# A change to a kernel

A Trainium2 kernel in raw Bass. Each change is traced through the code before it is run; then its result is given, and at the end why.

## The inputs

From the reference program:

~~~python
D_MODEL = 1024
BATCH = 1
SEQ = 512
DEPTH = 1
DEC_BATCH = 8
DEC_SEQ = 1
PAST_LEN = 4096
PAGE_SIZE = 128
W_CONF = D_MODEL // 2
CONF_K = 31
POOL_WINDOWS = (2, 4, 8, 16)
N_POOL_GROUPS = 4
W_POOL = D_MODEL // 2
POOL_GW = W_POOL // N_POOL_GROUPS
POOL_OUT_GW = D_MODEL // N_POOL_GROUPS
POOL_BUF = 15
W_SC = D_MODEL // 2
SC_K = 3
N_BRANCH = 3
SPLIT_SIZES = (W_CONF, W_CONF, W_POOL, W_SC, W_SC, W_SC, D_MODEL, D_MODEL, D_MODEL)
D_IN = 2 * W_CONF + W_POOL + 3 * W_SC + N_BRANCH * D_MODEL
N_GROUPS = 4
EXP_PER_GROUP = 4
N_EXPERTS = N_GROUPS * EXP_PER_GROUP
TOP_K_INNER = 2
D_FF_EXPERT = D_MODEL // 2
EPS = 1e-6
kernel_name = "hybrid_conv_pool_shortconv_hmoe_step"
~~~

The reference program's inputs, by name, type and shape:

~~~text
x_prompt: float32 [1, 512, 1024]
x_sample: float32 [8, 1, 1024]
state_conf: float32 [1, 8, 30, 512]
state_pool: float32 [1, 8, 15, 512]
state_sconv: float32 [1, 8, 2, 512]
c_prompt: float32 [1, 1024]
c_sample: float32 [8, 1024]
w_ada: float32 [1, 1024, 6144]
b_ada: float32 [1, 6144]
norm1_g: float32 [1, 1024]
norm2_g: float32 [1, 1024]
final_g: float32 [1024]
w_in: float32 [1, 1024, 6144]
conf_dw: float32 [1, 31, 512]
conf_dw_b: float32 [1, 512]
conf_ln_g: float32 [1, 512]
conf_ln_b: float32 [1, 512]
conf_pw: float32 [1, 512, 1024]
pool_w: float32 [1, 4, 128, 256]
pool_scale: float32 [1, 1024]
sc_dw: float32 [1, 3, 512]
sc_out: float32 [1, 512, 1024]
w_o: float32 [1, 1024, 1024]
router_g: float32 [1, 1024, 4]
router_g_b: float32 [1, 4]
router_e: float32 [1, 1024, 16]
router_e_b: float32 [1, 16]
exp_w1: float32 [1, 16, 1024, 512]
exp_w3: float32 [1, 16, 1024, 512]
exp_w2: float32 [1, 16, 512, 1024]
~~~

## The kernel

This version passes the check below. Parts that the changes do not touch are left out, as marked.

~~~python
from contextlib import ExitStack
import numpy as np
import concourse.bass as bass
from concourse import mybir
ALU = mybir.AluOpType
ACT = mybir.ActivationFunctionType
AX = mybir.AxisListType
F32 = mybir.dt.float32
F32R = mybir.dt.float32r
BF16 = mybir.dt.bfloat16
I32 = mybir.dt.int32
P = 128
D = 1024
KD = D // P
NP = 512
ND = 8
NT = NP + ND
HT = NT // 2
NTILE = NP // P + 1
W = D // 2
KW = W // P
# ... lines 22 to 28 left out
NE = NG * EG
FF = D // 2
KF = FF // P
EPS = 1e-6
COLS = 512
G_ADA = 6 * D // COLS
G_IN = DIN // COLS
# ... lines 36 to 49 left out
N_MIX = 4 * len(ITEMS)
N_APART = 2
C_LO = 32
N_WO = N_MIX + 9
N_EXP = N_WO + 8
MAX_TILES = NE + 2 * NT // P
LISTED = MAX_TILES + 1
CHOICES = 2 * NTILE
NR = NG + NE
END_EARLY = (0, 4)
END_ORDER = (0, 1, 4, 2, 3)
END_BANK = (6, 2, 0, 4, 6)
MERGE_ORDER = (4, 5, 6, 7, 0, 1, 2, 3)
# ... lines 63 to 65 left out
def trunk_step(nc, x_prompt, x_sample, state_conf, state_pool, state_sconv, c_prompt, c_sample, w_ada,
# ... lines 67 to 70 left out
    h2_dram = nc.dram_tensor("h2_rows", [NT, D], F32, kind="Internal").ap()
    y_dram = nc.dram_tensor("expert_rows", [MAX_TILES * P, D], F32, kind="Internal").ap()
    ctx = ExitStack()
    with ctx:
        def sb(name, shape, dt=F32):
            return ctx.enter_context(nc.sbuf_tensor(name, shape, dt))
        def sem(name):
            return ctx.enter_context(nc.semaphore(name))
# ... lines 79 to 81 left out
        hT_hi = sb("hT_hi", [P, KD, NT], F32R)
        hT_lo = sb("hT_lo", [P, KD, NT], F32R)
        region_a = sb("region_a", [P, 3 * KD * NT])
# ... lines 85 to 89 left out
        cT = sb("cT", [P, KD, C_LO + 16], F32R)
        fold = sb("fold", [C_LO + 16, ND + 1])
# ... lines 92 to 94 left out
        ones_w = sb("ones_w", [P, P])
        before = sb("before", [P, P], BF16)
# ... lines 97 to 101 left out
        c_pad = small[:, 0:16 * KD].rearrange("p (k s) -> p k s", k=KD)
# ... lines 103 to 116 left out
        ps = ctx.enter_context(nc.psum_tensor("ps", [P, 8, 512], F32))
# ... lines 118 to 160 left out
        gates = carve(region_a, 0, 3 * KD, NT)
        x1 = carve(region_a, 0, NTILE, D)
        bvec = carve(region_a, 5120, 5, D)
        G2, FG, G1, SH2, SC2 = range(5)
        sc2_dec = carve(region_a, 10240, D)
        n2b = carve(region_a, 11264, D)
        more_raw = [region_a[:, at:at + QUARTER] for at in range(7168, 12288, QUARTER)]
        mod = region_b[0:C_LO + 16, 0:2 * D]
        xnT = carve(region_b, 4280, KD, NP)
        nat_place = [region_b[:, at:at + QUARTER] for at in (2048, 3072, 8376, 9400, 10424, 11448, 12472)]
        nat_place.append(region_a[:, 9728:9728 + QUARTER])
        UA, UB, UC = CK - 1 + NT, PB + NT, SK - 1 + NT
        ua = carve(region_b, 0, KW, UA)
        va = carve(region_b, 2200, KW, NT)
        ub = carve(region_b, 4280, KW, UB)
        pooled = carve(region_b, 6420, KW, NT)
        uc = carve(region_b, 8500, KW, UC)
        sbr = carve(region_b, 10588, KW, NT)
        squares = carve(region_b, 0, KW, NT)
        rstdT = carve(region_b, 4280, NT)
# ... lines 181 to 201 left out
        xgT_hi, xgT_lo = (t[:, :, 0:P] for t in (hT_hi, hT_lo))
        actT_hi, actT_lo = (t[:, 0:KF, P:2 * P] for t in (hT_hi, hT_lo))
        first_hi, first_lo = (t[:, :, 2 * P:3 * P] for t in (hT_hi, hT_lo))
        tmp_a = sb("tmp_a", [P, UB])
        tmp_b = sb("tmp_b", [P, UB])
        sig = pooled[:, 2:4, :]
        rcount = sb("rcount", [P, 16])
        begun = carve(tmp_a, 0, CHOICES, LISTED + 1)
        in_tile = carve(tmp_a, 260, CHOICES * LISTED // 2).bitcast(BF16).rearrange("p (c m) -> p c m", m=LISTED)
        tile_parts = carve(tmp_b, 0, CHOICES * LISTED).bitcast(BF16).rearrange("p (c a m) -> p c a m", a=2, m=LISTED)
        tile_start = carve(tmp_b, 260, LISTED + 1)
# ... lines 213 to 244 left out
        ld_dec = sem("ld_dec")
        m_hi_done = sem("m_hi_done")
        m_lo_done = sem("m_lo_done")
# ... lines 248 to 261 left out
        z_done = sem("z_done")
        set_free = [sem(f"set_free{m}") for m in range(4)]
        z_dve = sem("z_dve")
        pads_ready = sem("pads_ready")
        conv_ready = sem("conv_ready")
        sq_ready = sem("sq_ready")
        centred = sem("centred")
        branch_b = sem("branch_b")
        branch_c = sem("branch_c")
        normed = sem("normed")
        branch_a = sem("branch_a")
        sbr_hi_done = sem("sbr_hi_done")
        sbr_lo_done = sem("sbr_lo_done")
        va_hi_done = sem("va_hi_done")
        va_lo_done = sem("va_lo_done")
        mix_done = sem("mix_done")
        tail_ready = sem("tail_ready")
# ... lines 279 to 284 stand in the diff
        h2T_done = sem("h2T_done")
        h2T_ready = sem("h2T_ready")
        logit_done = sem("logit_done")
        logits_ready = sem("logits_ready")
        diff_ready = sem("diff_ready")
        exp_ready = sem("exp_ready")
        onehot_ready = sem("onehot_ready")
        onehots_ready = sem("onehots_ready")
        count_done = sem("count_done")
        slots_ready = sem("slots_ready")
        first_marked = sem("first_marked")
        first_found = sem("first_found")
        first_half_hi = sem("first_half_hi")
        first_half_lo = sem("first_half_lo")
        first_half_turned = sem("first_half_turned")
        tokens_marked = sem("tokens_marked")
        tokens_found = sem("tokens_found")
# ... lines 302 to 324 left out
        gap_prepared = sem("gap_prepared")
# ... lines 326 to 331 left out
        dve_step = sem("dve_step")
# ... lines 333 to 363 left out
        def rows(i):
            return P if i < NP // P else ND
# ... lines 366 to 394 left out
        def _(sp):
# ... lines 396 to 403 left out
            def quarter(n):
                kind, g = ITEMS[n // 4]
                k = 2 * (n % 4)
                load(n, 2, (ada_v if kind == "a" else in_v)[:, k:k + 2, g * COLS:(g + 1) * COLS])
            def native(h):
                g, k = h // 4, 2 * (h % 4)
                sp.dma_start(nat_place[h].rearrange("p (k n) -> p k n", k=2), ada_v[:, k:k + 2, g * COLS:(g + 1) * COLS]).then_inc(nat_ready[h], 16)
# ... lines 411 to 413 left out
            for i in range(NP // P):
# ... lines 415 to 443 left out
            for b, w in enumerate((sc_out, conf_pw)):
# ... lines 445 to 449 left out
            for h in range(2):
                for q in range(4):
                    n = N_WO + 4 * h + q
                    free(n)
                    k = MERGE_ORDER[2 * q]
                    load(n, 2, wo_v[:, k:k + 2, h * COLS:(h + 1) * COLS])
# ... lines 456 to 476 left out
            def where_fresh(loads, c, wx, at, j, flags):
                fresh = sp.value_load(fresh_flags[0:1, flags, at], min_val=0, max_val=1)
                e = expert_of(at)
                with sp.If(fresh != 0):
                    loads(c, wx, e, j)
                with sp.If(fresh == 0):
                    for q in range(4):
                        turn_free(c + q, j)
                        _, ready, _ = raw_place(N_EXP + c + q)
                        sp.dma_start(kept_mark[0:1, c + q:c + q + 1], table[0:1, 0:1]).then_inc(ready, 16)
            def expert_of(at):
                return sp.value_load(tile_expert[0:1, at], min_val=0, max_val=NE - 1)
            def gap_load(h):
                g, q = G_ADA - 1 - h // 4, 2 * (h % 4)
                sp.dma_start(gap_place[h].rearrange("p (k n) -> p k n", k=2), ada_v[:, q:q + 2, g * COLS:(g + 1) * COLS]).then_inc(nat_ready[h], 16)
            sp.wait_ge(ld_dec, 16 * 3)
            sp.wait_ge(m_lo_done, KD)
# ... lines 494 to 500 stand in the diff
            gap_load(5)
            gap_load(6)
            gap_load(7)
            sp.wait_ge(table_ready, 6)
            last = sp.value_load(table[0:1, 1:2], min_val=NE - 1, max_val=MAX_TILES - 1)
            before_last = sp.value_load(table[0:1, 2:3], min_val=NE - 2, max_val=MAX_TILES - 2)
            sp.wait_ge(xg_ready, 16)
            sp.wait_ge(gap_used, 4 * G_GAP)
            up_weights(8, exp_w1, expert_of(slice(1, 2)), None)
            sp.dma_start(g2_bias, b_ada[0, 5 * D:6 * D].partition_broadcast(ND + 1)).then_inc(ld_mod, 16)
            sp.wait_ge(second_begun, 1)
            with sp.Fori(1, last) as j:
                where_fresh(up_weights, 0, exp_w3, bass.ds(j, 1), j, 1)
                where_fresh(down_weights, 4, None, bass.ds(j - 1, 1), j, 0)
                where_fresh(up_weights, 8, exp_w1, bass.ds(j + 1, 1), j, 0)
            down_weights(0, None, expert_of(bass.ds(before_last, 1)), last)
            up_weights(4, exp_w3, expert_of(bass.ds(last, 1)), last)
            down_weights(8, None, expert_of(bass.ds(last, 1)), last)
            for n, i in enumerate(END_ORDER):
                sp.wait_ge(out_ready, n + 1)
                dst = y_prompt[0, i * P:(i + 1) * P, :] if i < NP // P else y_sample.rearrange("b t d -> (b t) d")
                sp.dma_start(dst, x1[0:rows(i), i, :]).then_inc(out_stored, 16)
        @block.tensor
        def _(pe):
# ... lines 525 to 528 left out
            def split_weights(n, k):
                return slot(w_hi, split_slot(n), k), slot(w_lo, split_slot(n), k)
# ... lines 531 to 539 left out
            def ada_quarter(n, bank):
                q = n % 4
                pe.wait_ge(lo_done, n + 1)
                hi, lo = split_weights(n, 2)
                for k in range(2):
                    kk = 2 * q + k
                    pe.matmul(ps[0:C_LO + 16, bank, :], cT[:, kk, :], hi[:, k, :], start=(kk == 0), stop=False)
                    m = pe.matmul(ps[0:C_LO + 16, bank, :], cT[:, kk, :], lo[:, k, :], start=False, stop=(kk == KD - 1))
                m.then_inc(quarter_used, 1)
            def turn_x(k, bank):
                for i in range(NP // P):
# ... lines 551 to 561 left out
            def turn_states(part):
                pe.wait_ge(ld_states, 16 * len(state_loads))
                if part < 2:
                    for c in range(2):
                        for h in range(2):
                            o = 240 * c + 120 * h
                            pe.transpose(ps[:, 5, o:o + 120], conf_raw[0:120, h, (2 * part + c) * P:(2 * part + c + 1) * P], ident[0:120, 0:120])
                        t = pe.transpose(ps[:, 5, 480 + 16 * c:496 + 16 * c], sconv_raw[0:16, (2 * part + c) * P:(2 * part + c + 1) * P], ident[0:16, 0:16])
# ... lines 570 to 573 left out
            def native_quarter(h):
# ... lines 575 to 577 left out
                for k in range(2):
                    kk = 2 * q + k
                    m = pe.matmul(ps[0:16, 5 + g, :], c_pad[:, kk, :], w[:, k, :], start=(kk == 0), stop=(kk == KD - 1))
# ... lines 581 to 584 left out
            def turn_mod(g, bank, at):
# ... lines 586 to 589 left out
                for k in range(4):
                    o = at + 9 * k
                    part = mod[:, (4 * g + k) * P:(4 * g + k + 1) * P]
                    if g < G_NAT:
                        t = pe.transpose(ps[:, bank, o:o + 9], part[0:ND + 1, :], ident[0:ND + 1, 0:ND + 1])
                    else:
                        t = pe.matmul(ps[:, bank, o:o + 9], part, fold[:, :], start=True, stop=True)
# ... lines 597 to 624 left out
            def z_quarter(g, q):
                n = 4 * Z_AT[g] + q
                pe.wait_ge(lo_done, n + 1)
                hi, lo = split_weights(n, 2)
                for m in range(4):
# ... lines 630 to 638 left out
                    for k in range(2):
                        kk = 2 * q + k
                        if g == 0 and m == 0:
                            pe.wait_ge(hT_lo_done, kk + 2 + kk // 4)
                        first, final = kk == 0, kk == KD - 1
                        for w, x, start, stop in ((hi, hT_hi, first, False), (hi, hT_lo, False, False), (lo, hT_hi, False, final)):
                            for h in range(2):
                                mm = pe.matmul(ps[:, 2 * m + h, 0:HT], w[:, k, ms], x[:, kk, h * HT:(h + 1) * HT], start=start, stop=stop)
                    if q == 3 and m < 3:
                        mm.then_inc(z_done, 1)
                mm.then_inc(quarter_used, 1)
# ... lines 650 to 655 left out
                for q in range(4):
                    if kind == "a":
                        ada_quarter(4 * i + q, 4)
                    else:
                        z_quarter(g, q)
            unit = [0]
            def next_set():
                s = unit[0] % 4
                pe.wait_ge(set_free[s], 1 + G_IN + unit[0] // 4)
                unit[0] += 1
                return s
            def product(s, lhs, rhs, n):
                for k in range(n):
                    for h in range(2):
                        mm = pe.matmul(ps[:, 2 * s + h, 0:HT], lhs(k), rhs(k)[:, h * HT:(h + 1) * HT], start=(k == 0), stop=(k == n - 1))
                return mm.then_inc(mix_done, 1)
            def raw_weights(n, k):
# ... lines 673 to 680 stand in the diff
                t = pe.transpose(ps[0:23, 2 * s + 1, c * P:(c + 1) * P], ub[:, c, UB - 23:UB], ident[:, :])
            t.then_inc(mix_done, 1)
            s = next_set()
            pe.wait_ge(branch_c, KW)
            for c in range(KW):
                t = pe.transpose(ps[0:10, 2 * s, c * P:(c + 1) * P], uc[:, c, UC - 10:UC], ident[:, :])
            t.then_inc(mix_done, 1)
            pe.wait_ge(branch_b, len(WINDOWS))
            w = raw_weights(N_MIX, 4)
            for j in range(KD):
                g = j // 2
                product(next_set(), lambda k: w[:, g, (j % 2) * P:(j % 2 + 1) * P], lambda k: pooled[:, g, :], 1)
            pe.wait_ge(sq_ready, 1)
            product(next_set(), lambda k: ones_w[:, :], lambda k: squares[:, k, :], KW)
            for t in range(2 * KD):
                n = N_MIX + 1 + t // 2
                if t == 0:
                    pe.wait_ge(sbr_lo_done, KW)
                if t % 2 == 0:
                    pe.wait_ge(lo_done, splits(n))
                s = next_set()
                w_h, w_l = split_weights(n, KW)
                for k in range(KW):
                    kk = k + (KW if t < KD else 0)
                    if t == KD:
                        pe.wait_ge(va_lo_done, k + 1)
                    for w, x, start, stop in ((w_h, hT_hi, k == 0, False), (w_h, hT_lo, False, False), (w_l, hT_hi, False, k == KW - 1)):
# ... lines 708 to 717 stand in the diff
                pe.wait_ge(lo_done, splits(N_WO + q))
                for k in range(2):
                    pe.wait_ge(m_lo_done, 2 * q + k + 1)
                    if q == k == 0:
# ... lines 722 to 728 stand in the diff
                    pe.wait_ge(t_ready, i - 1)
# ... lines 730 to 736 stand in the diff
                    mm.then_inc(wo_done, 1)
            def router_turn(i):
                n = rows(i)
                pe.wait_ge(h2_ready, i + 1)
                if i >= 1:
                    pe.wait_ge(h2T_ready, i)
                for k in range(KD):
                    t = pe.transpose(ps[:, (i, 7)[k // 4], (k % 4) * P:(k % 4) * P + n], h2[i % 3][0:n, k * P:(k + 1) * P], ident[0:n, 0:n])
                t.then_inc(h2T_done, 1)
            def router_logits(i):
                n = rows(i)
                pe.wait_ge(h2T_ready, i + 1)
                for k in range(KD):
                    mm = pe.matmul(ps[0:n, i, 0:NR], h2T[:, k, 0:n], wrouter[:, k, :], start=(k == 0), stop=(k == KD - 1))
                mm.then_inc(logit_done, 1)
            pe.wait_ge(ld_router, 64)
            gap_at = [0]
            def gap_products(count):
                for n in range(gap_at[0], gap_at[0] + count):
                    h, kk = n // 2, n % 8
# ... lines 757 to 759 left out
                    mm = pe.matmul(ps[0:16, (6, 4)[n // 8], :], c_pad[:, kk, :], w[:, n % 2, :], start=(kk == 0), stop=(kk == KD - 1))
                    if n % 2:
                        mm.then_inc(gap_used, 1)
                gap_at[0] += count
            for i in range(NTILE + 2):
                if i < NTILE:
                    w_o_tile(i)
                if i == NTILE:
                    pe.wait_ge(t_ready, NTILE - 1)
                    pe.wait_ge(gap_prepared, 2)
# ... lines 770 to 780 left out
            for i in range(NTILE):
                for j in range(i + 1):
                    n = rows(j)
                    pe.matmul(ps[:, 7, i * NE:(i + 1) * NE], (before if j == i else ones16)[0:n, :], oh[0:n, j, :], start=(j == 0), stop=(j == i))
            for j in range(NTILE):
                n = rows(j)
                mm = pe.matmul(ps[:, 7, NTILE * NE:(NTILE + 1) * NE], ones16[0:n, :], oh[0:n, j, :], start=(j == 0), stop=(j == NTILE - 1))
            mm.then_inc(count_done, 1)
            gap_products(1)
            pe.wait_ge(first_marked, 1)
            for t in range(NTILE):
                n = rows(t)
                mm = pe.matmul(ps[:, 5, 0:2], first_row[0:n, t, :], tok_parts[0:n, t, :], start=(t == 0), stop=(t == NTILE - 1))
            mm.then_inc(first_found, 1)
# ... lines 795 to 800 left out
            def list_tokens():
                pe.wait_ge(tokens_marked, 3)
                for c in range(CHOICES):
                    n = rows(c % NTILE)
                    t = pe.matmul(ps[:, 7, 0:2 * LISTED], in_row[0:n, c, :], tile_parts[0:n, c, :, :].rearrange("p a m -> p (a m)"), start=(c == 0), stop=(c == CHOICES - 1))
                t.then_inc(tokens_found, 1)
            def up(c, j, bank, x=(xgT_hi, xgT_lo), quarters=range(4)):
                for q in quarters:
                    n = N_EXP + c + q
                    pe.wait_ge(lo_done, TURN * j + splits(n))
                    hi, lo = split_weights(n, 2)
                    for k in range(2):
                        kk = 2 * q + k
                        mm = three(ps[:, bank, :], (x[0][:, kk, :], x[1][:, kk, :]), (hi[:, k, :], lo[:, k, :]), kk == 0, kk == KD - 1)
                    mm.then_inc(quarter_used, 1)
            def down(c, j):
                for q in range(KF):
# ... lines 818 to 820 left out
                    for h in range(2):
                        hs = slice(h * COLS, (h + 1) * COLS)
                        mm = three(ps[:, 4 + h, :], x, (w_hi[:, split_slot(n), hs], w_lo[:, split_slot(n), hs]), q == 0, q == KF - 1)
                    mm.then_inc(quarter_used, 1)
# ... lines 825 to 830 left out
            for kk in range(KD):
                t = pe.transpose(ps[:, 2 + kk // 4, (kk % 4) * P:(kk % 4 + 1) * P], xg[:, kk * P:(kk + 1) * P], ident[:, :])
                if kk == 3:
# ... lines 834 to 875 left out
            def turn_shares(i):
                n = rows(i)
                out = ps[:, 0, i * P:(i + 1) * P] if i < NP // P else ps[:, 2, 0:P]
                for k in range(2):
                    mm = pe.matmul(out, in_last[0:n, k * NTILE + i, :], ident[0:n, :], start=(k == 0), stop=(k == 1))
                return mm
# ... lines 882 to 889 left out
            for p, (i, bank) in enumerate(zip(END_ORDER, END_BANK)):
                n = rows(i)
                if p == 4:
                    pe.wait_ge(x2_ready, 1)
                if i not in END_EARLY:
                    pe.wait_ge(pair_ready[i - 1], 32)
                    pe.wait_ge(diag_ready, 2 * i)
                    for k in range(2):
                        for h in range(2):
                            pe.matmul(ps[0:n, bank + h, :], diag[0:n, 2 * (i - 1) + k, 0:n], yg[i][k][0:n, h * COLS:(h + 1) * COLS], start=(k == 0), stop=False)
                for h in range(2):
                    if i == 0:
                        pe.wait_ge(y_out_done, last + 2 + h)
                    mm = pe.matmul(ps[:, bank + h, :], from_last[:, i * P:(i + 1) * P], y_t[:, h * COLS:(h + 1) * COLS], start=(i in END_EARLY), stop=True)
                mm.then_inc(rows_summed, 1)
        @block.scalar
        def _(act):
            steps = [0]
            def link(ins):
                steps[0] += 1
                ins.then_inc(act_step, 1)
                act.wait_ge(act_step, steps[0])
            def hi(n, turn=None):
# ... lines 913 to 922 left out
            act.activation(cT[:, :, 0:16], c_pad, ACT.Copy).then_inc(cT_split, 1)
            act.wait_ge(sums_ready, 1)
            act.activation(sums[:, 2, NTILE:NTILE + 1], sums[:, 1, NTILE:NTILE + 1], ACT.Sqrt).then_inc(act_warm, 1)
            def native_out(g):
                act.wait_ge(nat_used, 4 * g + 4)
                act.activation(mod[0:ND + 1, g * COLS:(g + 1) * COLS], ps[0:ND + 1, 5 + g, :], ACT.Copy).then_inc(nat_out, 1)
            native_out(0)
            for n, i in enumerate((4, 0, 1, 2, 3)):
# ... lines 931 to 933 left out
                act.activation(square_junk[0:rows(i), :], x_in[0:rows(i), i, :], ACT.Square, accum_out=sums[0:rows(i), 0, i:i + 1]).then_inc(ssq_ready, 1)
# ... lines 935 to 939 left out
            def input_sampled(half):
# ... lines 941 to 943 left out
                act.activation(hT_hi[:, ks, NP:NT], dec_in[:, ks, :], ACT.Copy).then_inc(hT_hi_done, 1)
            def input_prompt(k):
                act.activation(hT_hi[:, k, 0:NP], xnT[:, k, :], ACT.Identity, bias=shiftT[:, k, ND:ND + 1], scale=scaleT[:, k, ND:ND + 1]).then_inc(hT_hi_done, 1)
            hi(0)
            hi(1)
# ... lines 949 to 951 left out
            hi(2)
            hi(3)
            for k in range(4, KD):
                turned_x(k)
            hi(4)
            hi(5)
            hi(6)
            hi(7)
# ... lines 960 to 962 left out
            hi(8)
# ... lines 964 to 966 left out
            hi(9)
# ... lines 968 to 970 left out
            hi(10)
            hi(11)
            for n in range(N_HEAD + 4, N_HEAD + 7):
                hi(n)
# ... lines 975 to 982 left out
            for i in range(G_HEAD - G_NAT, len(ITEMS)):
# ... lines 984 to 1006 left out
                for n in range(4 * i + 7, min(4 * i + 11, N_MIX)):
                    hi(n)
            act.wait_ge(quarter_used, splits(N_MIX - 1))
            for c in range(KW):
                act.wait_ge(branch_c, c + 1)
                act.activation(hT_hi[:, KW + c, :], sbr[:, c, :], ACT.Copy).then_inc(sbr_hi_done, 1)
            hi(N_MIX + 1)
# ... lines 1014 to 1020 left out
            for n, (own, last, new_p, new_s) in enumerate(((CK - 1, CK - 2, conf_p, conf_s), (PB, PB - 1, pool_p, pool_s), (SK - 1, SK - 2, sconv_p, sconv_s))):
# ... lines 1022 to 1025 left out
            for c in range(KW):
                s = act.activation(squares[:, c, :], va[:, c, :], ACT.Square)
            s.then_inc(sq_ready, 1)
            for q in range(2, 5):
                hi(N_MIX + q)
            act.wait_ge(ms_ready, 2)
            act.activation(tmp_b[:, 0:NT], tmp_a[:, 0:NT], ACT.Sqrt).then_inc(root_ready, 1)
            for c in range(KW + 1):
                if c < KW:
                    act.wait_ge(normed, c + 1)
                    act.activation(va[:, c, :], va[:, c, :], ACT.Silu, bias=pT[:, c, R_LB:R_LB + 1], scale=pT[:, c, R_LG:R_LG + 1]).then_inc(branch_a, 1)
                if c:
                    act.wait_ge(branch_a, c)
                    act.activation(hT_hi[:, c - 1, :], va[:, c - 1, :], ACT.Copy).then_inc(va_hi_done, 1)
            for q in range(5, 9):
                hi(N_MIX + q)
            for p, j in enumerate(MERGE_ORDER):
# ... lines 1043 to 1045 left out
                act.activation(hT_hi[:, j, :], gates[:, KD + j, :], ACT.Copy).then_inc(m_hi_done, 1)
                if p in (0, 2, 3):
                    hi(N_WO + (p + 1) // 2)
            hi(N_WO + 3)
            act.wait_ge(m_lo_done, KD)
            act.wait_ge(mod_stored, 16)
            for n, dst in enumerate((G1, SH2, SC2)):
                act.dma_start(bvec[:, dst, :], mod_dram[ND, n * D:(n + 1) * D].partition_broadcast(P)).then_inc(ld_bcast, 16)
            act.dma_start(n2b, norm2_g[0].partition_broadcast(P)).then_inc(ld_bcast, 16)
            act.dma_start(bvec[:, FG, :], final_g.partition_broadcast(P)).then_inc(ld_bcast, 16)
            act.wait_ge(out_stored, 16 * 9)
            for n, dst in enumerate((g1_dec, sh2_dec, sc2_dec)):
                act.dma_start(dst[0:ND, :], mod_dram[0:ND, n * D:(n + 1) * D]).then_inc(ld_dec, 16)
            for i in range(NP // P):
                act.dma_start(x1[:, i, :], x_prompt[0, i * P:(i + 1) * P, :]).then_inc(ld_x, 16)
            act.dma_start(x1[0:ND, 4, :], x_sample.rearrange("b t d -> (b t) d")).then_inc(ld_x, 16)
            for q in range(4, 8):
                hi(N_WO + q)
            def his(first, end, j=None):
                for c in range(first, end):
                    hi(N_EXP + c, j)
            def squares_of(i):
                n = rows(i)
                act.wait_ge(x1_ready, i + 1)
                act.activation(sq_row[0:n, :], x1[0:n, i, :], ACT.Square, accum_out=sums[0:n, 0, i:i + 1]).then_inc(ssq_ready, 1)
            def root_of(i):
                n = rows(i)
                act.wait_ge(ms_ready, 3 + i)
                act.activation(sums[0:n, 2, i:i + 1], sums[0:n, 1, i:i + 1], ACT.Sqrt).then_inc(root_ready, 1)
            def store_h2(i):
                n = rows(i)
                act.wait_ge(h2_ready, i + 1)
                act.dma_start(h2_dram[i * P:i * P + n, :], h2[i % 3][0:n, :]).then_inc(h2_stored[i % 3], 16)
            def turned_h2(i):
                n = rows(i)
# ... lines 1081 to 1103 left out
            act.activation(g2_rows[:, COLS:D], ps[0:ND + 1, 6, :], ACT.Copy).then_inc(g2_out, 1)
# ... lines 1105 to 1129 left out
            act.activation(g2_rows[:, 0:COLS], ps[0:ND + 1, 4, :], ACT.Copy).then_inc(g2_out, 1)
# ... lines 1131 to 1160 left out
            act.activation(from_last[:, 0:NP], ps[:, 0, :], ACT.Copy).then_inc(from_last_ready, 1)
            act.activation(from_last[:, NP:], ps[:, 2, 0:P], ACT.Copy).then_inc(from_last_ready, 1)
            def scale_first(i):
                n = rows(i)
# ... lines 1165 to 1175 left out
            for h in range(2):
                act.activation(y_t[:, h * COLS:(h + 1) * COLS], ps[:, 4 + h, :], ACT.Copy).then_inc(y_out_done, 1)
            act.activation(sums[:, 2, 0:1], sums[:, 1, 0:1], ACT.Sqrt)
            for p, t in enumerate(END_ORDER):
                n = rows(t)
                act.wait_ge(x2_ready, p + 1)
                act.activation(sq_row[0:n, :], x1[0:n, t, :], ACT.Square, accum_out=sums[0:n, 0, NTILE + t:NTILE + t + 1]).then_inc(ssq_ready, 1)
# ... lines 1183 to 1186 left out
        def _(pool):
            pool.memset(ident[:, :], 0.0).then_inc(pool_chain, 1)
            pool.memset(before[:, :], 1.0).then_inc(pool_chain, 1)
            pool.memset(ones_w[:, :], 1.0 / W).then_inc(pool_chain, 1)
            pool.memset(ones16[:, :], 1.0).then_inc(pool_chain, 1)
            pool.iota(tok_id[:, :], [[0, 1]], base=0, channel_multiplier=1).then_inc(pool_chain, 1)
            pool.iota(tile_no[:, :], [[1, LISTED + 1]], base=0, channel_multiplier=0).then_inc(pool_chain, 1)
            pool.iota(slot_no[:, :], [[1, P]], base=0, channel_multiplier=0).then_inc(pool_chain, 1)
            pool.wait_ge(pool_chain, 7)
            pool.affine_select(out=ident[:, :], in_=ident[:, :], compare_op=ALU.not_equal, fill=1.0, base=0,
                               pattern=[[-1, P]], channel_multiplier=1).then_inc(const_ready, 1)
            pool.affine_select(out=before[:, :], in_=before[:, :], compare_op=ALU.is_gt, fill=0.0, base=0,
                               pattern=[[1, P]], channel_multiplier=-1).then_inc(const_ready, 1)
            def branch_rest(first, branch, hi_ready, signal):
                for c in range(KW):
                    pool.wait_ge(hi_ready, c + 1)
                    pool.tensor_tensor(hT_lo[:, first + c, :], branch[:, c, :], hT_hi[:, first + c, :].bitcast(F32), ALU.subtract).then_inc(signal, 1)
            pool.wait_ge(set_free[0], 1 + 1)
            pool.memset(zeros, 0.0).then_inc(pool_chain, 1)
            pool.wait_ge(pool_chain, 8)
            for t in range(NE, MAX_TILES):
# ... lines 1208 to 1213 stand in the diff
                pool.wait_ge(slot_idx_ready, j + 1)
                pool.sem_inc(gather_free, 1)
                pool.indirect_dma_start(xg, None, h2_dram, bass.IndirectOffsetOnAxis(ap=slot_idx[:, :], axis=0)).then_inc(xg_ready, 16)
            gather(0)
            pool.wait_ge(table_ready, 6)
            n_tiles = pool.value_load(table[0:1, 0:1], min_val=NE, max_val=MAX_TILES)
            pool.wait_ge(xgT_done, 1)
            gather(1)
            pool.sem_inc(second_begun, 1)
            with pool.Fori(2, n_tiles) as j:
                pool.wait_ge(xgT_done, j)
                gather(j)
            pool.wait_ge(ld_mod, 32)
            pool.wait_ge(g2_out, 2)
            pool.tensor_tensor(g2_rows, g2_rows, g2_bias, ALU.add).then_inc(g2_step, 1)
            pool.wait_ge(g2_step, 1)
            pool.dma_start(mod_dram[ND:ND + 1, 0:D], g2_rows[ND:ND + 1, :]).then_inc(gate_stored, 16)
# ... lines 1231 to 1240 left out
            for i in (0, 4, 1, 2, 3):
                n = rows(i)
# ... lines 1243 to 1249 left out
        def _(dve):
            steps = [0]
            def link(ins, signal=None, value=0):
                if signal is None:
                    steps[0] += 1
                ins.then_inc(dve_step if signal is None else signal, 1)
                dve.wait_ge(dve_step if signal is None else signal, steps[0] if signal is None else value)
# ... lines 1257 to 1267 left out
            for t in range(NTILE):
                dve.memset(tok_parts[0:rows(t), t, 0:1], float(t))
            dve.wait_ge(const_ready, 2)
            for t in range(NTILE):
                dve.tensor_copy(tok_parts[0:rows(t), t, 1:2], tok_id[0:rows(t), 0:1])
            def rest(out, whole, first):
                return dve.tensor_tensor(out, whole, first.bitcast(F32), ALU.subtract)
            def lo(n, turn=None):
# ... lines 1276 to 1278 left out
            dve.memset(cT[:, :, 16:C_LO].bitcast(F32), 0.0)
            link(dve.memset(small[:, :], 0.0))
            dve.wait_ge(turned, 1)
            link(dve.tensor_copy(c_pad[:, :, 0:ND + 1], ps[:, 0, 0:9 * KD].rearrange("p (k s) -> p k s", s=9)), turned_out, 1)
            dve.wait_ge(cT_split, 1)
            rest(cT[:, :, C_LO:C_LO + 16], c_pad, cT[:, :, 0:16]).then_inc(cT_split, 1)
            dve.tensor_tensor(fold[:, :], ident[0:C_LO + 16, 0:ND + 1], ident[0:C_LO + 16, C_LO:C_LO + ND + 1], ALU.add).then_inc(fold_ready, 1)
            def mod_group(g):
                cols = mod[:, g * COLS:(g + 1) * COLS] if g < G_HEAD else mod_rest[:, (g - G_HEAD) * COLS:(g - G_HEAD + 1) * COLS]
                dve.wait_ge(quarter_used, 4 * A_AT[g] + 4)
                if g < G_HEAD:
                    dve.tensor_copy(cols, ps[0:C_LO + 16, (4, 7)[g - G_NAT], :]).then_inc(mod_ready, 1)
# ... lines 1291 to 1293 left out
                dve.tensor_tensor(cols, ps[C_LO:C_LO + ND + 1, bank, :], cols, ALU.add).then_inc(mod_ready, 1)
# ... lines 1295 to 1299 left out
            def states_out(part):
                dve.wait_ge(turned, 3 + part)
                if part < 2:
                    dve.tensor_copy(confT[:, 2 * part:2 * part + 2, :, :].rearrange("p c s r -> p (c s r)"), ps[:, 5, 0:480])
                    dve.tensor_copy(sconvT[:, 2 * part:2 * part + 2, :, :].rearrange("p c s r -> p (c s r)"), ps[:, 5, 480:512])
# ... lines 1305 to 1327 left out
            def sampled_rest(half):
# ... lines 1329 to 1331 left out
                rest(hT_lo[:, ks, NP:NT], dec_in[:, ks, :], hT_hi[:, ks, NP:NT]).then_inc(hT_lo_done, 1)
            def prompt_sum(k):
# ... lines 1334 to 1336 left out
                dve.tensor_scalar((tmp_a, tmp_b)[k % 2][:, 0:NP], xnT[:, k, :], scaleT[:, k, ND:ND + 1], shiftT[:, k, ND:ND + 1], ALU.mult, ALU.add).then_inc(hT_sum, 1)
            def prompt_rest(k):
                dve.wait_ge(hT_sum, k + 1)
                dve.wait_ge(hT_hi_done, k + 2 + k // 4)
                rest(hT_lo[:, k, 0:NP], (tmp_a, tmp_b)[k % 2][:, 0:NP], hT_hi[:, k, 0:NP]).then_inc(hT_lo_done, 1)
            mean_squares()
            norm_root()
            for t in range(NTILE):
                dve.tensor_scalar(x_in[0:rows(t), t, :], x_in[0:rows(t), t, :], sums[0:rows(t), 3, t:t + 1], None, ALU.mult).then_inc(xn_ready, 1)
            for n in range(5):
                lo(n)
            params_out()
            mod_group(2)
            lo(5)
            lo(6)
            lo(7)
# ... lines 1353 to 1357 left out
            lo(8)
# ... lines 1359 to 1364 left out
            lo(9)
# ... lines 1366 to 1373 left out
            lo(10)
            lo(11)
            lo(N_HEAD + 4)
            lo(N_HEAD + 5)
# ... lines 1378 to 1385 left out
            def taps(t):
                for c in range(KW):
                    w = pT[:, c, R_TAPS + t:R_TAPS + t + 1]
                    if t:
                        dve.wait_ge(conv_step, KW * (t - 1) + c + 1)
                        dve.scalar_tensor_tensor(va[:, c, 0:NP], ua[:, c, t:t + NP], w, va[:, c, 0:NP], ALU.mult, ALU.add).then_inc(conv_step, 1)
                    else:
                        dve.wait_ge(z_dve, c + 1)
                        dve.tensor_scalar(va[:, c, 0:NP], ua[:, c, 0:NP], w, pT[:, c, R_CB:R_CB + 1], ALU.mult, ALU.add).then_inc(conv_step, 1)
            def conv_sampled():
# ... lines 1396 to 1399 left out
                va_d, ua_d = va[:, :, NP:NT], ua[:, :, CK - 1 + NP:UA]
# ... lines 1401 to 1404 left out
                dve.tensor_tensor(va_d, va_d, pT[:, :, R_CB:R_CB + 1].broadcast_to([P, KW, ND]), ALU.add).then_inc(conv_ready, 1)
            def pooling(g):
                w = WINDOWS[g]
                dve.wait_ge(set_free[g], 1 + 3)
                src, n = ub[:, g, 0:PB + NP], 1
                for dst in (tmp_a, tmp_b, tmp_a, tmp_b)[:g + 1]:
                    at = 2 * n - 1
                    link(dve.tensor_tensor(dst[:, at:PB + NP], src[:, at:PB + NP], src[:, at - n:PB + NP - n], ALU.add))
                    src, n = dst, 2 * n
                tok, tot, out = ub[:, g, PB:PB + NP], src[:, PB:PB + NP], pooled[:, g, 0:NP]
# ... lines 1415 to 1417 left out
                tok, out, tot = ub[:, g, PB + NP:UB], pooled[:, g, NP:NT], small[:, 32:40]
# ... lines 1419 to 1426 left out
            def short_conv(m):
                dve.wait_ge(set_free[m], 1 + 6)
                tap = [pT[:, m, R_STAPS + t:R_STAPS + t + 1] for t in range(SK)]
                acc = tmp_a[:, 0:NP]
                link(dve.tensor_scalar(acc, uc[:, m, 0:NP], tap[0], None, ALU.mult))
                link(dve.scalar_tensor_tensor(acc, uc[:, m, 1:1 + NP], tap[1], acc, ALU.mult, ALU.add))
                link(dve.scalar_tensor_tensor(acc, uc[:, m, 2:2 + NP], tap[2], acc, ALU.mult, ALU.add))
                link(dve.tensor_tensor(sbr[:, m, 0:NP], sbr[:, m, 0:NP], acc, ALU.mult))
                acc = tmp_a[:, 0:ND]
                link(dve.tensor_scalar(acc, sconvT[:, m, :, 0:1].rearrange("p s r -> p (s r)"), tap[0], None, ALU.mult))
                link(dve.scalar_tensor_tensor(acc, sconvT[:, m, :, 1:2].rearrange("p s r -> p (s r)"), tap[1], acc, ALU.mult, ALU.add))
                link(dve.scalar_tensor_tensor(acc, uc[:, m, SK - 1 + NP:UC], tap[2], acc, ALU.mult, ALU.add))
                link(dve.tensor_tensor(sbr[:, m, NP:NT], sbr[:, m, NP:NT], acc, ALU.mult), branch_c, m + 1)
            for n in range(N_HEAD + 6, N_MIX):
                kind, g = ITEMS[n // 4]
                q = 4 * g + n % 4 if kind == "z" else -1
                if n == 4 * Z_AT[1] + 7:
                    glu()
                elif n == 4 * Z_AT[5] + 7:
                    times_s_c()
                lo(n)
                if n % 4 == 0 and ITEMS[n // 4 - 1][0] == "a":
                    if ITEMS[n // 4 - 1][1] - G_HEAD < 3:
                        states_out(ITEMS[n // 4 - 1][1] - G_HEAD)
                    mod_group(ITEMS[n // 4 - 1][1])
                if 11 <= q < 11 + CK:
                    taps(q - 11)
                elif q == 11 + CK:
                    conv_sampled()
                elif 11 + CK < q <= 11 + CK + len(WINDOWS):
# ... lines 1457 to 1464 stand in the diff
            def unit(n):
                dve.wait_ge(*unit_done(n))
                return n % 4
            def free_at(n):
                return 1 + G_IN + n // 4 + 1
            for j in range(KD):
                s = unit(3 + j)
                dve.scalar_tensor_tensor(split(gates[:, KD + j, :]), halves(s), pT[:, j % 4, R_PS + j // 4:R_PS + j // 4 + 1], split(gates[:, KD + j, :]), ALU.mult, ALU.mult).then_inc(set_free[s], 1)
            lo(N_MIX + 1)
            s = unit(11)
            link(dve.tensor_scalar(split(tmp_b[:, 0:NT]), halves(s), EPS, None, ALU.add), set_free[s], free_at(11))
            dve.tensor_copy(tmp_a[:, 0:NT], tmp_b[:, 0:NT]).then_inc(ms_ready, 1)
            dve.wait_ge(ms_ready, 2)
            lo(N_MIX + 2)
            lo(N_MIX + 3)
            rsqrt(tmp_a[:, 0:NT], tmp_b[:, 0:NT], rstdT, tmp_b[:, 0:NT], 2)
            def merged_rest(p):
                dve.wait_ge(m_hi_done, p + 1)
                j = MERGE_ORDER[p]
                rest(hT_lo[:, j, :], gates[:, KD + j, :], hT_hi[:, j, :]).then_inc(m_lo_done, 1)
            def merge(t):
                first, j = (2 * KD, t) if t < KD else (0, MERGE_ORDER[t - KD])
                s = unit(12 + t)
                tmp = (tmp_a, tmp_b)[t % 2][:, 0:NT]
                link(dve.tensor_tensor(split(tmp), halves(s), split(gates[:, first + j, :]), ALU.mult), set_free[s], free_at(12 + t))
                dve.tensor_tensor(gates[:, KD + j, :], gates[:, KD + j, :], tmp, ALU.add).then_inc(merged, 1)
            for c in range(KW):
                if c in (0, 3):
                    merge(c // 3)
                dve.tensor_tensor(va[:, c, :], va[:, c, :], rstdT, ALU.mult).then_inc(normed, 1)
            lo(N_MIX + 4)
            for t in range(2, 2 * KD):
                merge(t)
                if KD < t <= KD + 4:
                    merged_rest(t - KD - 1)
                if t >= 3 and t % 2:
                    lo(N_MIX + 4 + t // 2)
            for p in range(4, KD):
                merged_rest(p)
            lo(N_WO + 3)
            dve.wait_ge(merged, 2 * KD)
            for r in range(4):
                dve.memset(rank4[:, r:r + 1], 4.0 - r)
            for pad in (tiles16, scan_a, scan_b):
                dve.memset(pad[:, 0:8], 0.0)
            link(dve.memset(logits[:, :, :], 0.0))
            for q in (4, 5):
                lo(N_WO + q)
# ... lines 1513 to 1520 stand in the diff
            dve.wait_ge(ld_router, 64)
            def los(first, end, j=None):
                for c in range(first, end):
                    lo(N_EXP + c, j)
            def row_means(i, col, n_ssq, n_root):
                n = rows(i)
                dve.wait_ge(ssq_ready, n_ssq)
                link(dve.tensor_scalar(sums[0:n, 1, col:col + 1], sums[0:n, 0, col:col + 1], 1.0 / D, EPS, ALU.mult, ALU.add), ms_ready, n_root)
            def row_rsqrt(i, col, n_root):
                n = rows(i)
                ms, root, out = (sums[0:n, r, col:col + 1] for r in (1, 2, 3))
                dve.wait_ge(root_ready, n_root)
                link(dve.reciprocal(out, root))
                link(dve.scalar_tensor_tensor(root, out, ms, out, ALU.mult, ALU.mult))
                link(dve.tensor_scalar(root, root, -0.5, 1.5, ALU.mult, ALU.add))
                link(dve.tensor_tensor(out, out, root, ALU.mult))
                return out
            def logit_tile(i):
                n = rows(i)
                dve.wait_ge(logit_done, i + 1)
                dve.tensor_tensor(logits[0:n, i, :], ps[0:n, i, 0:NR], rbias[0:n, :], ALU.add).then_inc(logits_ready, 1)
            def gate1(i):
                return bvec[:, G1, :] if i < NP // P else g1_dec[0:ND, :]
            def residual_left(i):
                n = rows(i)
# ... lines 1546 to 1555 stand in the diff
                n = rows(i)
                if i >= 3:
                    dve.wait_ge(h2T_done, i - 2)
                    dve.wait_ge(h2_stored[i % 3], 16 * (i // 3))
                sc2 = bvec[0:n, SC2, :] if i < NP // P else sc2_dec[0:ND, :]
                link(dve.tensor_tensor(h2[i % 3][0:n, :], x1[0:n, i, :], sc2, ALU.mult))
            def second_norm(i):
                n = rows(i)
                r = row_rsqrt(i, i, 3 + i)
                shift = bvec[0:n, SH2, :] if i < NP // P else sh2_dec[0:ND, :]
                dve.scalar_tensor_tensor(h2[i % 3][0:n, :], h2[i % 3][0:n, :], r, shift, ALU.mult, ALU.add).then_inc(h2_ready, 1)
            dve.wait_ge(quarter_used, splits(N_WO + 3))
            residual_left(0)
            residual_left(1)
            for i in range(NTILE):
                residual_right(i)
                scaled(i)
                if i == 0:
# ... lines 1574 to 1635 left out
            for full in range(2, (NT + P - 1) // P):
# ... lines 1637 to 1732 left out
            for e, i in enumerate(END_EARLY):
                n = rows(i)
# ... lines 1735 to 1737 left out
                g2 = bvec[0:n, G2, :] if i < NP // P else g2_dec[0:ND, :]
                link(dve.scalar_tensor_tensor(y, y, share_part[0:n, 1, i:i + 1], yg[i][0][0:n, :], ALU.mult, ALU.add))
                link(dve.tensor_tensor(y, y, g2, ALU.mult))
                link(dve.tensor_tensor(x1[0:n, i, :], x1[0:n, i, :], y, ALU.add))
            for p in range(NTILE + 2):
                if p < NTILE:
                    i, bank = END_ORDER[p], END_BANK[p]
                    n = rows(i)
                    y = yg[i][0][0:n, :]
                    dve.wait_ge(rows_summed, p + 1)
                    g2 = bvec[0:n, G2, :] if i < NP // P else g2_dec[0:ND, :]
                    link(dve.tensor_tensor(split(y), ps[0:n, bank:bank + 2, :], split(g2), ALU.mult))
                    dve.tensor_tensor(x1[0:n, i, :], x1[0:n, i, :], y, ALU.add).then_inc(x2_ready, 1)
# ... lines 1751 to 1753 left out
                if p >= 2:
                    t = END_ORDER[p - 2]
                    r = row_rsqrt(t, NTILE + t, 3 + NTILE + p - 2)
                    dve.scalar_tensor_tensor(x1[0:rows(t), t, :], x1[0:rows(t), t, :], r, bvec[0:rows(t), FG, :], ALU.mult, ALU.mult).then_inc(out_ready, 1)
# ... lines 1758 to 1761 left out
_OUTS = [(1, NP, D), (ND, 1, D), (1, 1, CK - 1, W), (1, ND, CK - 1, W), (1, 1, PB, W), (1, ND, PB, W),
         (1, 1, SK - 1, W), (1, ND, SK - 1, W)]
def kernel(**inputs):
# ... lines 1765 to 1772 left out
    for i, shape in enumerate(_OUTS):
# ... lines 1774 to 1777 left out
~~~

## The check

Each version is built for the chip and then run in the instruction-level simulator with its race detector on. The run must end, and the outputs must be finite and agree with the reference within bounds. A version can fail by a data race, a semaphore race, a deadlock, NaN or inf, wrong values, a read of memory that it has not written, or a refusal by the build. The simulator fills memory that was never written with NaN and refuses most reads of bytes that still belong to an earlier tile.

## Change 1, to the kernel above

~~~diff
--- before.py
+++ after.py
@@ -279,6 +279,9 @@
         merged = sem("merged")
         wo_done = sem("wo_done")
         t_ready = sem("t_ready")
+        sampled_ready = sem("sampled_ready")
+        pair_summed = sem("pair_summed")
+        va_summed = sem("va_summed")
         x1_ready = sem("x1_ready")
         h2_ready = sem("h2_ready")
         h2_stored = [sem(f"h2_stored{i}") for i in range(3)]
@@ -494,7 +497,7 @@
             for h in range(3):
                 gap_load(h)
             up_weights(0, exp_w1, 0, None)
-            sp.wait_ge(gap_prepared, 1)
+            sp.wait_ge(gap_prepared, 2)
             gap_load(3)
             up_weights(4, exp_w3, 0, None)
             sp.wait_ge(h2_ready, NTILE)
@@ -673,8 +676,8 @@
                 place, ready, count = raw_place(n)
                 pe.wait_ge(ready, count)
                 return place.rearrange("p (k n) -> p k n", k=k)
-            pe.wait_ge(conv_ready, 1)
-            product(next_set(), lambda k: ones_w[:, :], lambda k: va[:, k, :], KW)
+            pe.wait_ge(va_summed, 1)
+            product(next_set(), lambda k: ones_w[:, :], lambda k: tmp_b[:, 0:NT], 1)
             s = next_set()
             for c in range(KW):
                 pe.transpose(ps[0:38, 2 * s, c * P:(c + 1) * P], ua[:, c, UA - 38:UA], ident[:, :])
@@ -708,10 +711,17 @@
                         for h in range(2):
                             mm = pe.matmul(ps[:, 2 * s + h, 0:HT], w[:, k, (t % 2) * P:(t % 2 + 1) * P], x[:, kk, h * HT:(h + 1) * HT], start=start, stop=stop)
                 mm.then_inc(unit_done(12 + t)[0], 1)
+            def w_o_rows(i):
+                return P if i < NTILE - 1 else C_LO + ND
             def w_o_part(out, i, q, k, w):
                 n = rows(i)
                 hi, lo = w
                 kk = MERGE_ORDER[2 * q + k]
+                if i == NTILE - 1:
+                    pe.wait_ge(sampled_ready, 2 * q + k + 1)
+                    x = cT[:, kk, 0:C_LO + ND]
+                    pe.matmul(out, x, hi[:, k, :], start=(q == 0 and k == 0), stop=False)
+                    return pe.matmul(out, x, lo[:, k, :], start=False, stop=(q == 3 and k == 1))
                 x = (hT_hi[:, kk, i * P:i * P + n], hT_lo[:, kk, i * P:i * P + n])
                 return three(out, x, (hi[:, k, :], lo[:, k, :]), q == 0 and k == 0, q == 3 and k == 1)
             for q in range(4):
@@ -722,7 +732,7 @@
                         for m in range(4):
                             pe.wait_ge(set_free[m], 1 + G_IN + 7)
                     for i in range(NTILE):
-                        mm = w_o_part(ps[0:rows(i), i, :], i, q, k, split_weights(N_WO + q, 2))
+                        mm = w_o_part(ps[0:w_o_rows(i), i, :], i, q, k, split_weights(N_WO + q, 2))
                 mm.then_inc(quarter_used, 1)
             def w_o_tile(i):
                 if i >= 2:
@@ -730,7 +740,7 @@
                 for q in range(4):
                     pe.wait_ge(lo_done, splits(N_WO + 4 + q))
                     for k in range(2):
-                        mm = w_o_part(ps[0:rows(i), 5 + i % 2, :], i, q, k, split_weights(N_WO + 4 + q, 2))
+                        mm = w_o_part(ps[0:w_o_rows(i), 5 + i % 2, :], i, q, k, split_weights(N_WO + 4 + q, 2))
                     if i == NTILE - 1:
                         mm.then_inc(quarter_used, 1)
                 if i < NTILE - 1:
@@ -1208,6 +1218,11 @@
                 pool.dma_start(y_dram[t * P:(t + 1) * P, :], zeros).then_inc(y_zeroed, 16)
             branch_rest(KW, sbr, sbr_hi_done, sbr_lo_done)
             branch_rest(0, va, va_hi_done, va_lo_done)
+            pool.wait_ge(gap_prepared, 1)
+            for p, j in enumerate(MERGE_ORDER):
+                pool.wait_ge(m_lo_done, p + 1)
+                pool.tensor_copy(cT[:, j, 0:ND], hT_hi[:, j, NP:NT])
+                pool.tensor_copy(cT[:, j, C_LO:C_LO + ND], hT_lo[:, j, NP:NT]).then_inc(sampled_ready, 1)
             for p in range(3):
                 pool.wait_ge(h2_stored[p], 16 * ((NTILE + 2 - p) // 3))
             def gather(j):
@@ -1457,8 +1472,13 @@
                     pooling(q - 12 - CK)
                 if q >= 44:
                     short_conv(q - 44)
+            dve.wait_ge(conv_ready, 1)
+            link(dve.tensor_tensor(c_pad, cT[:, :, 0:16].bitcast(F32), cT[:, :, C_LO:C_LO + 16].bitcast(F32), ALU.add), gap_prepared, 1)
+            dve.tensor_tensor(tmp_b[:, 0:NT], va[:, 0, :], va[:, 1, :], ALU.add).then_inc(pair_summed, 1)
+            dve.tensor_tensor(tmp_a[:, 0:NT], va[:, 2, :], va[:, 3, :], ALU.add).then_inc(pair_summed, 1)
+            dve.wait_ge(pair_summed, 2)
+            dve.tensor_tensor(tmp_b[:, 0:NT], tmp_b[:, 0:NT], tmp_a[:, 0:NT], ALU.add).then_inc(va_summed, 1)
             dve.wait_ge(mix_done, 1)
-            dve.wait_ge(conv_ready, 1)
             for c in range(KW):
                 s = dve.tensor_tensor(split(va[:, c, :]), split(va[:, c, :]), halves(0), ALU.subtract)
                 s.then_inc(centred if c < KW - 1 else set_free[0], 1)
@@ -1513,8 +1533,7 @@
             dve.wait_ge(ld_bcast, 16 * 5)
             dve.wait_ge(ld_dec, 16 * 3)
             link(dve.scalar_tensor_tensor(bvec[:, SC2, :], bvec[:, SC2, :], 1.0, n2b, ALU.add, ALU.mult))
-            link(dve.scalar_tensor_tensor(sc2_dec[0:ND, :], sc2_dec[0:ND, :], 1.0, n2b[0:ND, :], ALU.add, ALU.mult), gap_prepared, 1)
-            link(dve.tensor_tensor(c_pad, cT[:, :, 0:16].bitcast(F32), cT[:, :, C_LO:C_LO + 16].bitcast(F32), ALU.add), gap_prepared, 2)
+            link(dve.scalar_tensor_tensor(sc2_dec[0:ND, :], sc2_dec[0:ND, :], 1.0, n2b[0:ND, :], ALU.add, ALU.mult), gap_prepared, 2)
             for q in (6, 7):
                 lo(N_WO + q)
             dve.wait_ge(ld_x, 16 * NTILE)
@@ -1546,10 +1565,16 @@
                 part = t_row[0:n, 0:COLS]
                 link(dve.tensor_tensor(part, ps[0:n, i, :], gate1(i)[:, 0:COLS], ALU.mult))
                 link(dve.tensor_tensor(x1[0:n, i, 0:COLS], x1[0:n, i, 0:COLS], part, ALU.add))
+                if i == NTILE - 1:
+                    link(dve.tensor_tensor(part, ps[C_LO:C_LO + n, i, :], gate1(i)[:, 0:COLS], ALU.mult))
+                    link(dve.tensor_tensor(x1[0:n, i, 0:COLS], x1[0:n, i, 0:COLS], part, ALU.add))
             def residual_right(i):
                 n = rows(i)
                 dve.wait_ge(*((wo_done, i + 1) if i < NTILE - 1 else (quarter_used, splits(N_WO + 7))))
                 part = t_row[0:n, COLS:D]
+                if i == NTILE - 1:
+                    link(dve.tensor_tensor(part, ps[C_LO:C_LO + n, 5 + i % 2, :], gate1(i)[:, COLS:D], ALU.mult))
+                    link(dve.tensor_tensor(x1[0:n, i, COLS:D], x1[0:n, i, COLS:D], part, ALU.add))
                 link(dve.tensor_tensor(part, ps[0:n, 5 + i % 2, :], gate1(i)[:, COLS:D], ALU.mult), t_ready, i + 1)
                 link(dve.tensor_tensor(x1[0:n, i, COLS:D], x1[0:n, i, COLS:D], part, ALU.add), x1_ready, i + 1)
             def scaled(i):
~~~

### Trace

1. Hunks in order.
 - Three semaphores: `sampled_ready`, `pair_summed`, `va_summed`.
 - The sync engine waits for `gap_prepared` 2 instead of 1 before `gap_load(3)`.
 - PE's first mixing product reads `tmp_b[:, 0:NT]` once, gated by `va_summed`, not four `va` blocks gated by `conv_ready`.
 - `w_o_rows(4)` is 40. For i = 4, `w_o_part` takes `cT[:, kk, 0:40]` in two matmuls; both callers widen their output for it, in banks 4 and 5.
 - Pool copies the eight sampled columns of `hT_hi` and `hT_lo` into `cT`.
 - DVE rebuilds `c_pad` earlier, with `gap_prepared` 1, and adds the four `va` blocks in `tmp_b` and `tmp_a`.
 - The scale of `sc2_dec` now brings `gap_prepared` to 2.
 - Both residual functions add PSUM rows 32..39 for i = 4.

2. `gap_prepared`. The only increments printed are the two DVE links, in order: value 1 after the `c_pad` sum, value 2 after `sc2_dec` is scaled. The old code had these swapped. Does each waiter get what it needs? `gap_load(3)` may overwrite `n2b`, whose last reader is the `sc2_dec` instruction; it now waits for 2, after that reader. PE's `pe.wait_ge(gap_prepared, 2)` covers `c_pad` too, since 1 precedes 2. Pool waits for 1, which is the `cT` read. All three fit.

3. Is `c_pad` still intact at the gap products, having been rebuilt earlier? In DVE's z loop, the printed writer inside it is `tot = small[:, 32:40]` in `pooling`. With CK = 31, pooling runs at q = 43..46, and short_conv at q = 44..47. All lie in the loop over n below N_MIX, before the new sum. `merge`, `rsqrt` and `merged_rest` name `tmp_a`, `tmp_b`, `rstdT`, `gates`, not `small`. The memsets of `rank4`, `tiles16`, `scan_a`, `scan_b` and `logits` now come after the rebuild. Could they alias it? In the passing code the rebuild followed them and would have destroyed the memset contents, so an alias is implausible; their carving is in left-out lines.

4. Sources of the rebuild: `cT[:, :, 0:16]` from ACT and 32..47 from DVE, both signalled by `cT_split`, long before. Native matmuls that read the old `c_pad` belong to the head, whose results DVE has already followed. The shapes [128, 8, 16] match on all three operands, and all are SBUF at partition 0.

5. The `va` sum. `dve.wait_ge(conv_ready, 1)` follows `conv_sampled`, whose last instruction carries it, after taps(30). The blocks then hold all 520 columns. `tmp_b` = va0+va1 and `tmp_a` = va2+va3 each increment `pair_summed`; the wait for 2 needs both; the in-place sum signals `va_summed`. Earlier use of `tmp_a` by `short_conv(3)` was linked through `branch_c`. Both buffers have UB = 535 columns, so 520 fit.

6. Who overwrites `tmp_b` while PE reads it? PE's product has n = 1, h = 0 and 1, each 260 columns, start and stop true, and then `mix_done` reaches 1. DVE next waits for `mix_done` 1; its next `tmp_b` write is after `unit(11)`. The subtraction into `va` has also no reader on PE any more. Numerically, ones/512 times the sum equals the previous sum of four products, up to fp32 rounding. The unit count and `mix_done` count do not change.

7. Does the later gate close a cycle? PE waits for DVE to leave its z loop. In that loop DVE needs `lo(n)` for n below N_MIX, `set_free[m]` and z results, all from PE work issued before the product. No printed wait in the loop needs `mix_done`. The next PE transposes of `ua` lost `conv_ready`, but `va_summed` follows it on DVE, so they are still ordered.

8. Pool's copies. For p = 0, j = 4: the wait for `m_lo_done` 1 follows DVE's `rest` on j = 4, which itself waited for `m_hi_done` 1. So both sources at columns 512..519 are complete. For p = 4, j = 0, value 5; last p = 7, j = 3, value 8. Source and destination are SBUF, eight F32R columns, legal for Pool. Only the second copy increments. Does this cover the first? The Trainium skill's GPSIMD page says a core starts the next instruction after finishing its share of the former, and that completion needs all eight cores; the second's completion thus implies the first's shares were finished. ACT's squares use the same one-signal form, though the page's rule, not that, carries this.

9. Could Pool overwrite `cT` while an ada matmul still reads it? Ada quarters are issued on PE before any product. `m_lo_done` 1 comes after DVE waited for a unit of index 12 or more, and PE completes matmuls in order per the Trainium skill's TensorE page. Ordered. DVE's read of `cT` precedes `gap_prepared` 1, which Pool waits for.

10. PE's reads: q = 0, k = 0 waits for `sampled_ready` 1 and takes kk = MERGE_ORDER[0] = 4; q = 2, k = 0 waits for 5, kk = 0; last waits for 8, kk = 3. Same order as Pool's. For the second half all eight are already met. Pool reaches these copies after `branch_rest` only, whose signals come before PE's w_o phase, so no cycle.

11. Uninitialised columns? Columns 8..15 hold the old `c_pad` hi, 16..31 were set to zero, 32..39 are the new lo. Rows 0..7 of the product are hi·(w_hi+w_lo), rows 32..39 lo·(w_hi+w_lo). Their sum is the complete product, with lo·lo besides. Rows 8..31 are never read as results.

12. Accumulation flags. In bank 4, start at q = k = 0, first matmul only; stop at q = 3, k = 1. Output [40, 512] fp32 is one bank, quadrants 0 and 1. One group per bank. In bank 5 the tile i = 4 waits for `t_ready` 3, after `residual_right(2)` read that bank. Bank 4's earlier users are released by the `set_free` waits at q = k = 0.

13. DVE reads `ps[32:40, 4, :]` with `g1_dec[0:8]` and output `t_row[0:8]`. A PSUM operand beside an SBUF one starting elsewhere appears in `mod_group`, and no instruction takes two PSUM inputs. In `residual_left(4)` the linked order is: product, add, product, add; `part` is reused only after its reader. In `residual_right(4)` the new pair precedes the row 0..7 pair, so `t_ready` 5 and `x1_ready` 5 come after all bank-5 reads. Does something write bank 4 before the lo rows are read? `router_turn(4)` waits for `h2_ready` 5, behind `x1`. The gap products on bank 4 (n of 8 and more) already had to follow reads of rows 0..7 there; which call reaches n = 8 before what lies partly in left-out lines 770 to 780, and the call to `residual_left(4)` is also left out.

14. The build: three more semaphores; the full count stands in left-out lines and cannot be formed. No new SBUF is allocated. M = 40 in F32R is smaller than the 48 that ada uses.

15. Nothing found leads to a failure. The riskiest access is PE's read of `cT[:, kk, 0:40]`, closed by `pe.wait_ge(sampled_ready, 2 * q + k + 1)` with Pool's waits on `gap_prepared` and `m_lo_done`. What remains is the unseen bank-4 schedule and the semaphore total. The forecast is a pass.

Verdict before the run: it passes the check (chance of passing: 83 in 100).

### Result

The version passed the check. It also gave the right result on a Trainium2 chip.

## Why change 1 passed

A near version failed with a data race:

~~~text
RaceCondition: Single-core race (core 0)
WRITE(region_a) without proper synchronization with prior op READ(region_a) which is DVE instruction #472, but this WRITE is only synchronized with DVE instructions through #471. The current op is SDMA packets on HWDGE queue of SP (qSPDynamicHW) engines 0,1,2,3,4,5,6,7,8,9,10,11,12,13,14,15 (#125 on engine 0).
[cut]
~~~

From that version to this one:

~~~diff
--- before.py
+++ after.py
@@ -498,5 +498,5 @@
                 gap_load(h)
             up_weights(0, exp_w1, 0, None)
-            sp.wait_ge(gap_prepared, 1)
+            sp.wait_ge(gap_prepared, 2)
             gap_load(3)
             up_weights(4, exp_w3, 0, None)
~~~

It holds because the change swaps the meaning of `gap_prepared`, and the sync engine's wait moves with it. Value 1 now means only that `c_pad` is rebuilt, early on DVE. Value 2 comes from the `sc2_dec` link, after both readers of `n2b` in `region_a`: the linked `bvec[:, SC2, :]` scale, then the `sc2_dec` scale itself. `sp.wait_ge(gap_prepared, 2)` therefore puts `gap_load(3)` behind both.

The near version differs only in waiting for 1. The early `c_pad` sum meets that, so the sync engine's DMA could write `region_a` while DVE still had to read it. The message names exactly such a pair: an SP queue write against DVE read #472, ordered only through #471. #472 is likely one of the two `n2b` readers; the message does not say which, and the definition of `gap_place` is left out.

Before the change, value 1 was itself the `sc2_dec` link, so a wait for 1 was enough.

The deciding rule comes from the code and the message: a semaphore value orders a write only behind the instructions that precede the increment reaching that value. The pass and the correct chip result cover this version; the near version on a chip is not run.

The trace in hindsight. Step 2 decided it: it set `gap_load(3)` against the last reader of `n2b` and matched the wait for 2 to it. That `gap_load(3)` overlaps `n2b` was a guess there, since `gap_place` is unprinted; the near run supports it.

Step 10 is false in "after `branch_rest` only": Pool also waits there for `gap_prepared` 1 and `m_lo_done` 1 to 8. No cycle follows.

Step 7 is too narrow in "all from PE work issued before the product": every printed increment of `set_free` is on DVE, not on PE. Its finding of no cycle stands, since the run ended.

Step 4's "whose results DVE has already followed" was unproved: the printed evacuation, `native_out`, is on ACT. Steps 3, 13 and 14 rested on left-out carving, the bank-4 schedule and the semaphore count; the pass settles these for the simulator and the build.

To carry over. When a change reorders the increments of a counting semaphore, list every waiter and check that its value still comes after the last reader of the bytes it goes on to overwrite.
